# A change to a kernel

A Trainium2 kernel in raw Bass. Each change is traced through the code before it is run; then its result is given, and at the end why.

## The inputs

From the reference program:

~~~python
D_MODEL = 1024
BATCH = 1
SEQ = 1024
DEPTH = 1
GRID_W = 64
CONV_W = 512
CONV_K = 3
N_HEADS = 8
HEAD_DIM = 64
ATTN_W = N_HEADS * HEAD_DIM
WIN_R = 8
WIN_C = 16
Q_ROWS = 8
Q_COLS = 16
K_COLS = 32
N_CBLK = GRID_W // Q_COLS
NEG_INF = -1e30
N_BRANCH = 2
PROJ_W = 3 * CONV_W + 3 * ATTN_W + N_BRANCH * D_MODEL
N_EXPERTS = 32
TOP_K = 4
D_EXPERT = D_MODEL
SWIGLU_ALPHA = 1.702
SWIGLU_LIMIT = 7.0
MOE_BLOCK = 128
NORM_EPS = 1e-6
kernel_name = "hybrid_shortconv_natten_moe_block"
_drawn_inputs = setup_inputs
def setup_inputs(seed: int = 0) -> dict:
    key = jax.random.key(seed)
    ks = jax.random.split(key, 20)
    f32 = jnp.float32
    nrm = lambda k, shape, scale: jax.random.normal(k, shape, f32) * scale
    L, D, E, F = DEPTH, D_MODEL, N_EXPERTS, D_EXPERT
    return {
        'x': nrm(ks[0], (BATCH, SEQ, D), 1.0),
        'norm_mix': 1.0 + nrm(ks[1], (L, D), 0.01),
        'w_in': nrm(ks[2], (L, D, PROJ_W), D ** -0.5),
        'conv_w': nrm(ks[3], (L, CONV_K, CONV_W), CONV_K ** -0.5),
        'w_out_conv': nrm(ks[4], (L, CONV_W, D), CONV_W ** -0.5),
        'q_norm': 1.0 + nrm(ks[5], (L, HEAD_DIM), 0.01),
        'k_norm': 1.0 + nrm(ks[6], (L, HEAD_DIM), 0.01),
        'rpb': nrm(ks[7], (L, N_HEADS, 2 * WIN_R - 1, 2 * WIN_C - 1), 0.02),
        'w_out_attn': nrm(ks[8], (L, ATTN_W, D), ATTN_W ** -0.5),
        'w_o': nrm(ks[9], (L, D, D), D ** -0.5),
        'norm_ffn': 1.0 + nrm(ks[10], (L, D), 0.01),
        'w_router': nrm(ks[11], (L, D, E), D ** -0.5),
        'b_router': nrm(ks[12], (L, E), 0.01),
        'w_gate': nrm(ks[13], (L, E, D, F), D ** -0.5),
        'b_gate': nrm(ks[14], (L, E, F), 0.01),
        'w_up': nrm(ks[15], (L, E, D, F), D ** -0.5),
        'b_up': nrm(ks[16], (L, E, F), 0.01),
        'w_down': nrm(ks[17], (L, E, F, D), F ** -0.5),
        'b_down': nrm(ks[18], (L, E, D), 0.01),
    }
def setup_inputs(seed=0):
    import zlib
    import numpy as np
    out = dict(_drawn_inputs(seed))
    spreads = {}
    factors = {'q_norm': 7.264,
     'k_norm': 8.0,
     'rpb': 17.458,
     'b_gate': 8.0,
     'b_up': 21.606,
     'b_down': 8.0}
    for name, (base, spread) in spreads.items():
        noise = np.random.default_rng([zlib.crc32(name.encode()), seed]).standard_normal(out[name].shape)
        drawn = base * np.exp(spread * noise) if base else spread * noise
        out[name] = __import__('jax').numpy.asarray(drawn.astype(out[name].dtype))
    for name, factor in factors.items():
        out[name] = (out[name] * factor).astype(out[name].dtype)
    return out
~~~

## The kernel

This version passes the check below. Parts that the changes do not touch are left out, as marked.

~~~python
from contextlib import ExitStack
import numpy as np
import concourse.bass as bass
from concourse import mybir
F32 = mybir.dt.float32
F32R = mybir.dt.float32r
BF16 = mybir.dt.bfloat16
I32 = mybir.dt.int32
U32 = mybir.dt.uint32
ALU = mybir.AluOpType
ACT = mybir.ActivationFunctionType
AX = mybir.AxisListType
P = 128
D = 1024
# ... lines 15 to 31 left out
MAX_PASSES = E + S * TOPK // SLOTS
NT = MAX_PASSES + 4
DUMMY = S
ROWS_OUT = S + 2 * P
EPS = 1e-6
LIMIT, ALPHA = 7.0, 1.702
GU_CHUNKS = 8
D_CHUNKS = 4
PASS_CHUNKS = GU_CHUNKS + D_CHUNKS
CH = 2048
RING = 6
NSLOT = PASS_CHUNKS
SPLIT = 6
QD = 256
QT = 32
MSLOT = 4
# ... lines 48 to 53 stand in the diff
    flat = pad.reshape(HEADS, -1)
    q = np.arange(P)
    start = (7 - q // QC) * 63 + 15 - q % QC
    windows = flat[:, start[:, None] + np.arange(WIN)[None, :]]
    return {
        "x": a["x"][0], "nmix": cols(a["norm_mix"][0]), "w_in": a["w_in"][0],
        "convw": np.ascontiguousarray(a["conv_w"][0].reshape(3, 4, P).transpose(2, 0, 1).reshape(P, 12)),
        "w_oc": a["w_out_conv"][0],
        "qkgain": np.stack([np.tile(a["k_norm"][0], 2), np.tile(a["q_norm"][0], 2)], 1),
        "windows": np.ascontiguousarray(windows), "w_oa": a["w_out_attn"][0], "w_o": a["w_o"][0],
        "nffn": a["norm_ffn"], "nffnc": cols(a["norm_ffn"][0]), "w_r": a["w_router"][0], "b_r": a["b_router"],
        "w_gate": a["w_gate"][0], "b_gate": a["b_gate"][0], "w_up": a["w_up"][0], "b_up": a["b_up"][0],
        "w_down": a["w_down"][0], "b_down": a["b_down"][0],
    }
def window_masks():
    out = np.zeros((P, 2, 3, KR, KC), np.float32)
    q = np.arange(P)
    for rb in range(2):
        r = 8 * rb + q // QC
        rs = np.clip(r - WIN_R // 2, 0, ROWS - WIN_R)
        kr = ROW_BASE[rb] + np.arange(KR)
        row_ok = (kr[None] >= rs[:, None]) & (kr[None] < rs[:, None] + WIN_R)
        for cb in (0, 1, 3):
            c = QC * cb + q % QC
            cs = np.clip(c - WIN_C // 2, 0, GRID_W - WIN_C)
            kc = COL_BASE[cb] + np.arange(KC)
            col_ok = (kc[None] >= cs[:, None]) & (kc[None] < cs[:, None] + WIN_C)
            ok = row_ok[:, :, None] & col_ok[:, None, :]
            out[:, rb, COL_VAR[cb]] = np.where(ok, 0.0, BIG)
    return out.reshape(P, 6 * KEYS)
def build(nc, A, out):
    ctx = ExitStack()
    with ctx:
        def sem(name):
            return ctx.enter_context(nc.semaphore(name))
# ... lines 89 to 129 left out
        table = sb("table", [1, 2 * NT + 1], I32)
# ... lines 131 to 244 left out
        w_hi = sb("w_hi", [P, SPLIT, CH], F32R, where=moe)
# ... lines 246 to 263 left out
        consts_in = sem("consts_in"); masks_in = sem("masks_in")
        tile_hi = sem("tile_hi"); tile_lo = sem("tile_lo"); front_hi_ok = sem("front_hi_ok"); front_lo_ok = sem("front_lo_ok")
        made = sem("made")
        pool_c = sem("pool_c")
        zero_out = sem("zero_out")
        x_in = [sem(f"x_in{i}") for i in range(2)]
        w_in = [sem(f"w_in{i}") for i in range(MSLOT)]
        xsq = sem("xsq"); xvar = sem("xvar"); xrs = sem("xrs"); xnorm = sem("xnorm")
        xtr = sem("xtr"); xev = sem("xev")
        proj = sem("proj")
        qsq = sem("qsq"); qred = sem("qred"); qvar = sem("qvar"); qrs = sem("qrs"); qnorm = sem("qnorm"); qtr = sem("qtr"); qev = sem("qev")
        gain_ok = sem("gain_ok"); gain_in = sem("gain_in")
        vev = sem("vev"); v_moved = sem("v_moved")
        win_in = sem("win_in"); bias_ok = sem("bias_ok")
        sc = sem("sc"); smin = sem("smin"); sexp = sem("sexp"); sinv = sem("sinv"); snorm = sem("snorm")
        ptr = sem("ptr"); pev = sem("pev"); pvd = sem("pvd"); oev = sem("oev")
        uev = sem("uev"); cmul = sem("cmul"); cconv = sem("cconv"); bmul = sem("bmul")
        mtile = sem("mtile"); msig = sem("msig"); h_hi_ok = sem("h_hi_ok"); h_lo_ok = sem("h_lo_ok"); gate_hi_ok = sem("gate_hi_ok"); gate_lo_ok = sem("gate_lo_ok"); mmul = sem("mmul"); madd = sem("madd"); mhi = sem("mhi"); mixd = sem("mixd")
        yo_hi_ok = sem("yo_hi_ok"); yo_lo_ok = sem("yo_lo_ok"); merge_hi_ok = sem("merge_hi_ok"); merge_lo_ok = sem("merge_lo_ok"); wo_hi_ok = sem("wo_hi_ok"); wo_lo_ok = sem("wo_lo_ok")
        e_mm = sem("e_mm"); xe_in = [sem(f"xe_in{i}") for i in range(2)]; e_x1 = sem("e_x1"); e_sq = sem("e_sq"); e_var = sem("e_var"); e_rs = sem("e_rs")
        e_xn = sem("e_xn"); e_tr = sem("e_tr"); e_ht = sem("e_ht"); e_pt = sem("e_pt"); e_cp = sem("e_cp"); fold_ok = sem("fold_ok"); e_lg = sem("e_lg"); e_lc = sem("e_lc"); e_mx = sem("e_mx"); e_ix = sem("e_ix")
        x1_out = [sem(f"x1_out{i}") for i in range(2)]; h2_out = [sem(f"h2_out{i}") for i in range(2)]
        f_dve = sem("f_dve"); f_nm = sem("f_nm"); f_exp = sem("f_exp"); f_pe = sem("f_pe"); f_bf = sem("f_bf"); f_gate = sem("f_gate"); f_slot = sem("f_slot"); f_col = sem("f_col"); f_row = sem("f_row"); table_ok = sem("table_ok"); f_first = sem("f_first"); f_num = sem("f_num")
# ... lines 287 to 293 stand in the diff
        g_xtr = sem("g_xtr"); g_xhi = sem("g_xhi"); g_xlo = sem("g_xlo")
        g_base = sem("g_base"); g_col = sem("g_col"); g_pick = sem("g_pick"); g_imm = sem("g_imm"); g_ich = sem("g_ich"); g_rows = sem("g_rows")
        g_shift = sem("g_shift"); g_copy = sem("g_copy"); g_free = sem("g_free")
        g_gat = sem("g_gat"); g_gatb = sem("g_gatb"); g_sc = sem("g_sc"); g_scb = sem("g_scb")
        held = sem("held")
        items = []
        wk = A["w_in"].rearrange("(k p) n -> p k n", p=P)
        for c0 in (2560, 2048, 1536):
            for kh in range(2):
                items.append([(wk[:, 4 * kh:4 * kh + 4, c0:c0 + 512], 0, 4, 512)])
        for j in range(4):
            items.append([(wk[:, :, P * j:P * j + P], 0, 8, P), (wk[:, :, 1024 + P * j:1024 + P * j + P], 1024, 8, P)])
            items.append([(wk[:, :, 512 + P * j:512 + P * j + P], 0, 8, P)])
        woc = A["w_oc"].rearrange("(k p) n -> p k n", p=P)
        woa = A["w_oa"].rearrange("(k p) n -> p k n", p=P)
# ... lines 309 to 316 left out
        for n, it in enumerate(items):
# ... lines 318 to 345 left out
        def chunk_at(p, c0):
            return 12 * p + c0, c0 % NSLOT, c0 % SPLIT, p + c0 // NSLOT
        def raw_of(c0):
            slot = c0 % NSLOT
            return ring[:, slot, :] if slot < RING else late_raw[:, slot - RING, :]
        def lo_of(c0):
            slot = NSLOT - 1 if c0 == 0 else c0 % NSLOT
            return ring_lo[:, slot, :] if slot < RING else late_lo[:, slot - RING, :]
        def hold(e, s, value):
            e.wait_ge(s, value)
            e.sem_inc(held, 1)
        block = ctx.enter_context(nc.Block())
        @block.sync
        def _(e):
# ... lines 360 to 372 left out
            for j, b in enumerate(("b_gate", "b_up", "b_down")):
# ... lines 374 to 403 left out
            wg = A["w_gate"].rearrange("e (k p) n -> p e k n", p=P)
            wu = A["w_up"].rearrange("e (k p) n -> p e k n", p=P)
            wd = A["w_down"].rearrange("e (k p) n -> p e k n", p=P)
            def load_gate_up(p, c0, k, ex):
                _, slot, _, _ = chunk_at(p, c0)
                for j, w in enumerate((wg, wu)):
                    src = w[:, bass.ds(ex, 1), k:k + 1, :].rearrange("p e k n -> p (e k n)")
                    e.dma_start(raw_of(c0)[:, D * j:D * j + D], src).then_inc(g_w[slot], 16)
# ... lines 412 to 430 left out
            def load_down(p, c0, c, ex):
                _, slot, _, _ = chunk_at(p, c0)
                for j in range(2):
                    src = wd[:, bass.ds(ex, 1), 2 * c + j:2 * c + j + 1, :].rearrange("p e k n -> p (e k n)")
                    e.dma_start(raw_of(c0)[:, D * j:D * j + D], src).then_inc(g_w[slot], 16)
            def load_bias_gu(ex):
                e.dma_start(brow_gu[0:3, :].rearrange("i (j n) -> i j n", j=2),
                            bias_parts[0:2, :, bass.ds(ex, 1), :].rearrange("j i e n -> i j (e n)")).then_inc(g_bgu, 16)
                for i in range(1, 4):
                    e.dma_start(brow_gu[QT * i:QT * i + 3, 512 * i:512 * i + 512],
                                bias_parts[i // 2, :, bass.ds(ex, 1), 512 * (i % 2):512 * (i % 2) + 512].rearrange("i e n -> i (e n)")).then_inc(g_bgu, 16)
            def load_bias_d(ex):
                e.dma_start(brow_d[0:3, :], bias_parts[2, :, bass.ds(ex, 1), :].rearrange("i e n -> i (e n)")).then_inc(g_bd, 16)
                e.dma_start(brow_d[QT:QT + 3, 512:D], bias_parts[2, :, bass.ds(ex, 1), 512:D].rearrange("i e n -> i (e n)")).then_inc(g_bd, 16)
            def room(p, c0):
                hold(e, g_chunk, 12 * p + (c0 - NSLOT + 1))
# ... lines 447 to 459 left out
            n_loop = e.value_load(table[0:1, 2 * NT:2 * NT + 1], min_val=1, max_val=MAX_PASSES - 1)
            ex1 = e.value_load(table[0:1, 1:2], min_val=0, max_val=E - 1)
            for k in range(4):
                if k == 3:
                    hold(e, g_chunk, 1)
                load_gate_up(0, 8 + k, k, ex1)
            def loads_of_pass(p, last):
                ex = e.value_load(table[0:1, bass.ds(p, 1)], min_val=0, max_val=E - 1)
                exn = e.value_load(table[0:1, bass.ds(p + 1, 1)], min_val=0, max_val=E - 1)
# ... lines 469 to 481 left out
                else:
                    exnn = e.value_load(table[0:1, bass.ds(p + 2, 1)], min_val=0, max_val=E - 1)
# ... lines 484 to 489 left out
            exl = e.value_load(table[0:1, bass.ds(n_loop + 1, 1)], min_val=0, max_val=E - 1)
            hold(e, g_chunk, 12 * n_loop + 20)
# ... lines 492 to 496 left out
        def _(e):
            e.sem_inc(g_free, 1)
# ... lines 499 to 536 left out
            for hp in range(HEADS // 2):
# ... lines 538 to 542 left out
                for v in range(6):
                    rb, cv = v // 3, v % 3
                    r0, c0 = (4, 0)[rb], (16, 8, 0)[cv]
                    for i in range(2):
# ... lines 547 to 550 left out
                        e.tensor_tensor(bias[:, 2 * (v % 3) + i, :].rearrange("p (r c) -> p r c", r=KR),
                                        masks[:, v, :].rearrange("p (r c) -> p r c", r=KR),
                                        win[:, i, r0:r0 + KR, c0:c0 + KC], ALU.subtract).then_inc(bias_ok, 1)
# ... lines 554 to 557 left out
            def first_rest(h):
                e.wait_ge(g_hi, 1)
                cols = slice(D * h, D * h + D)
                e.tensor_tensor(lo_of(0)[:, cols], raw_of(0)[:, cols], w_hi[:, 0, cols].bitcast(F32), ALU.subtract).then_inc(first_lo, 1)
# ... lines 562 to 571 left out
            def pick_tokens(n, many=TT):
                hold(e, g_col, n)
                hold(e, g_imm, n)
                for t in range(many):
                    e.tensor_scalar(pick[:, t, :], iota_bf[:, :], slot_col[:, t, :], None, ALU.is_equal).then_inc(g_pick, 1)
            def gather(n, first):
                hold(e, g_rows, n + 1)
                if not first:
                    hold(e, g_xtr, n)
                e.indirect_dma_start(out=xg[:, :], out_offset=None, in_=h2_rows,
                                     in_offset=bass.IndirectOffsetOnAxis(ap=idx_new[:, 0:1], axis=0)).then_inc(g_gat, 16)
                e.indirect_dma_start(out=xgb[:, :], out_offset=None, in_=h2_quarters,
                                     in_offset=bass.IndirectOffsetOnAxis(ap=idx_new[:, 1:2], axis=0)).then_inc(g_gatb, 16)
            def scatter(n1):
                hold(e, g_y, 2 * n1 + 2)
                e.indirect_dma_start(out=out, out_offset=bass.IndirectOffsetOnAxis(ap=idx_cur[:, 0:1], axis=0),
                                     in_=ys[:, :], in_offset=None, compute_op=ALU.add).then_inc(g_sc, 16)
                e.indirect_dma_start(out=out_quarters, out_offset=bass.IndirectOffsetOnAxis(ap=idx_cur[:, 1:2], axis=0),
                                     in_=ysb[:, :], in_offset=None, compute_op=ALU.add).then_inc(g_scb, 16)
            def scattered(n):
                hold(e, g_sc, 16 * n)
                hold(e, g_scb, 16 * n)
            e.wait_ge(made, 10)
            gather(0, True)
            gather(1, False)
            pick_tokens(2, 4)
            e.wait_ge(table_ok, 1)
            n_loop = e.value_load(table[0:1, 2 * NT:2 * NT + 1], min_val=1, max_val=MAX_PASSES - 1)
            with e.Fori(0, n_loop) as p:
                gather(p + 2, False)
# ... lines 602 to 607 stand in the diff
            for i in range(2):
                scatter(n_loop + i)
                scattered(n_loop + i)
                e.sem_inc(g_free, 1)
            hold(e, g_y, 2 * n_loop + 5)
            e.indirect_dma_start(out=out_quarters, out_offset=bass.IndirectOffsetOnAxis(ap=idx_cur[:, 1:2], axis=0),
                                 in_=ysb[:, :], in_offset=None, compute_op=ALU.add).then_inc(g_scb, 16)
            hold(e, g_y, 2 * n_loop + 6)
            e.indirect_dma_start(out=out, out_offset=bass.IndirectOffsetOnAxis(ap=idx_cur[:, 0:1], axis=0),
                                 in_=ys[:, :], in_offset=None, compute_op=ALU.add).then_inc(g_sc, 16)
            scattered(n_loop + 2)
        @block.scalar
        def _(e):
            e.sem_inc(g_warm, 1)
            e.sem_inc(g_y, 2)
# ... lines 623 to 786 left out
            def round_weights(p, c0, fresh):
                at, slot, hs, uses = chunk_at(p, c0)
                if not fresh:
                    e.wait_ge(g_chunk, at - SPLIT + 1)
                e.wait_ge(g_w[slot], 32 * uses + 32)
                e.activation(w_hi[:, hs, :], raw_of(c0), ACT.Copy).then_inc(g_hi, 1)
            def round_rows(n, hi, small, at, at_b):
                e.wait_ge(g_xtr, n + 1)
                e.activation(small[:, :, :].rearrange("p i t -> p (i t)"), bank[at_b][:, 0:PICKS], ACT.Copy)
                for i in range(2):
                    e.activation(hi[:, 4 * i:4 * i + 4, :], bank[at + i][:, :].rearrange("p (k t) -> p k t", k=4), ACT.Copy).then_inc(g_xhi, 1)
            def sigmoid(n, hb):
                hold(e, g_ev, 2 * n + 1)
                with e.If(hb > 0):
                    e.activation(stb[:, :], gtb[:, :], ACT.Sigmoid, scale=ALPHA)
                e.activation(st[:, :], gt[:, :], ACT.Sigmoid, scale=ALPHA).then_inc(g_sig, 1)
            def act_rows(n, hb, at, at_b, hi=aT_hi, small=aTb):
                hold(e, g_atr, n + 1)
                with e.If(hb > 0):
                    e.activation(small[:, :, :].rearrange("p i t -> p (i t)"), bank[at_b][:, 0:PICKS], ACT.Copy)
                for i in range(2):
                    e.activation(hi[:, 4 * i:4 * i + 4, :], bank[at + i][:, :].rearrange("p (k t) -> p k t", k=4), ACT.Copy).then_inc(g_ahi, 1)
            def y_out(n1, hb):
# ... lines 810 to 813 left out
                with e.If(hb > 0):
                    e.activation(ysb[:, :], bank[7][:, 0:QD], ACT.Copy, scale=gate_cur[:, 1:2])
                e.wait_ge(g_chunk, 12 * n1 + 8)
# ... lines 817 to 825 left out
            for k in range(MSLOT, SPLIT):
                round_weights(0, k, True)
            e.activation(warm[:, :], half[:, 0:1], ACT.Sigmoid)
            for k in range(SPLIT, GU_CHUNKS):
# ... lines 830 to 833 left out
            n_loop = e.value_load(table[0:1, 2 * NT:2 * NT + 1], min_val=1, max_val=MAX_PASSES - 1)
            hb0 = e.value_load(table[0:1, NT:NT + 1], min_val=0, max_val=1)
            round_weights(0, 8 + 1, False)
            sigmoid(0, hb0)
            with e.Fori(0, n_loop) as p:
                e.wait_ge(g_warm, 1 + p)
                e.activation(warm[:, :], half[:, 0:1], ACT.Sigmoid).then_inc(g_warm, 1)
                hb = e.value_load(table[0:1, bass.ds(p + NT, 1)], min_val=0, max_val=1)
                hbn = e.value_load(table[0:1, bass.ds(p + (NT + 1), 1)], min_val=0, max_val=1)
                round_weights(p, 8 + 2, False)
                with e.If(p > 0):
                    hbl = e.value_load(table[0:1, bass.ds(p + (NT - 1), 1)], min_val=0, max_val=1)
# ... lines 846 to 848 left out
                act_rows(p, hb, 4, 7)
# ... lines 850 to 858 left out
            hbl = e.value_load(table[0:1, bass.ds(n_loop + (NT - 1), 1)], min_val=0, max_val=1)
            hbm = e.value_load(table[0:1, bass.ds(n_loop + NT, 1)], min_val=0, max_val=1)
            hbe = e.value_load(table[0:1, bass.ds(n_loop + (NT + 1), 1)], min_val=0, max_val=1)
# ... lines 862 to 878 left out
            hold(e, g_d, n_loop + 3)
            with e.If(hbe > 0):
# ... lines 881 to 885 left out
        def _(e):
# ... lines 887 to 901 left out
            e.sem_inc(g_shift, 1)
            def row_terms():
# ... lines 904 to 921 left out
                e.tensor_tensor(row_step[:, 1:2], quarter[:, 3:4], row_base[:, 1:2], ALU.subtract).then_inc(rows_ok, 1)
            def moe_bias(i):
# ... lines 924 to 926 left out
                elif i < 4:
                    e.wait_ge(bias_dv, 2 * i - 1)
                    e.tensor_tensor(bias_rest, bias_in if i == 1 else bias_rest, bias_bf[i - 1], ALU.subtract).then_inc(bias_dv, 1)
                    e.wait_ge(bias_dv, 2 * i)
                    e.tensor_copy(bias_bf[i], bias_rest).then_inc(bias_dv, 1)
            def rest_of_front(it):
                e.wait_ge(front_hi_ok, it + 1)
                e.tensor_tensor(front_lo(it), ring[:, it % MSLOT, :], front_hi(it).bitcast(F32), ALU.subtract).then_inc(front_lo_ok, 1)
            def rest_of_tile(n):
                t, (hi, lo) = n % TT, front_tile(n)
                e.wait_ge(tile_hi, n)
                e.tensor_tensor(lo, hT[:, :, P * t:P * t + P], hi.bitcast(F32), ALU.subtract).then_inc(tile_lo, 1)
# ... lines 939 to 1043 left out
            def rest_of_gate_weights(n):
                e.wait_ge(gate_hi_ok, n + 1)
                s = (IT_MERGE + 2 * n) % MSLOT
                e.tensor_tensor(ring_lo[:, s, :], ring[:, s, :], gate_hi[:, n % 2, :].bitcast(F32), ALU.subtract).then_inc(gate_lo_ok, 1)
            def rest_of_merge_weights(n):
                e.wait_ge(merge_hi_ok, n + 1)
                s = (IT_MERGE + 2 * n + 1) % MSLOT
                e.tensor_tensor(ring_lo[:, s, 0:D], ring[:, s, 0:D], merge_hi[:, :].bitcast(F32), ALU.subtract).then_inc(merge_lo_ok, 1)
            def rest_of_rows_in(hf):
                if hf == 0:
                    e.wait_ge(proj, 3 * TT + 23)
                for k in range(KT):
                    e.wait_ge(h_hi_ok, 8 * hf + k + 1)
                    e.tensor_tensor(h_lo[hf][:, k, :], hT[:, k, HALF[hf]], h_hi[hf][:, k, :].bitcast(F32), ALU.subtract).then_inc(h_lo_ok, 1)
            def rest_of_branches(hf):
                for k in range(KT):
                    e.wait_ge(yo_hi_ok, 8 * hf + k + 1)
                    branch = (ypre, oT)[k // 4]
                    e.tensor_tensor(yo_lo[hf][:, k, :], branch[:, k % 4, HALF[hf]], yo_hi[hf][:, k, :].bitcast(F32), ALU.subtract).then_inc(yo_lo_ok, 1)
            def rest_of_out_weights(j):
                e.wait_ge(wo_hi_ok, j + 1)
                s = (IT_WO + j) % MSLOT
                if j < 2:
                    e.tensor_tensor(ring_lo[:, s, :], ring[:, s, :], gate_hi[:, j, :].bitcast(F32), ALU.subtract).then_inc(wo_lo_ok, 1)
                else:
                    e.tensor_tensor(ring_lo[:, s, :].rearrange("p (a n) -> p a n", a=4), ring[:, s, :].rearrange("p (a n) -> p a n", a=4),
                                    wo_hi_late[:, 4 * j - 8:4 * j - 4, :].bitcast(F32), ALU.subtract).then_inc(wo_lo_ok, 1)
# ... lines 1071 to 1075 left out
            for n in range(16):
# ... lines 1077 to 1093 left out
                e.tensor_tensor(mixed_lo[hf][:, d, :], tmp[2], mixed_hi[:, d, HALF[hf]].bitcast(F32), ALU.subtract).then_inc(mixd, 1)
# ... lines 1095 to 1130 left out
            def gates_of(t):
# ... lines 1132 to 1138 left out
                link(e.tensor_tensor(gsm[:, 1, :, :], gsm[:, 0, :, :], rows_bf[:, t:t + 2, :, 3], ALU.subtract))
                link(e.tensor_copy(rows_bf[:, t:t + 2, :, 4], gsm[:, 1, :, :]))
                link(e.tensor_tensor(rows_bf[:, t:t + 2, :, 5], gsm[:, 1, :, :], rows_bf[:, t:t + 2, :, 4], ALU.subtract))
                e.sem_inc(f_gate, 1)
# ... lines 1143 to 1192 left out
            def row_numbers(n, at):
                e.wait_ge(g_imm, n + 1)
                k = 4 * (n - 1)
                e.tensor_copy(islot[:, :], bank[at][:, 0:12]).then_inc(g_ich, 1)
# ... lines 1197 to 1208 left out
                e.sem_inc(g_ich, 1)
            def rest_of_weights(p, c0):
                at, slot, hs, _ = chunk_at(p, c0)
                e.wait_ge(g_hi, at + 1)
                e.tensor_tensor(lo_of(c0), raw_of(c0), w_hi[:, hs, :].bitcast(F32), ALU.subtract).then_inc(g_lo, 1)
            def small_taken(b, groups):
                with e.If(b > 0):
                    hold(e, g_small, groups)
            def rest_of_rows(n, hi, lo, at):
                e.wait_ge(g_xhi, 2 * n + 2)
                for i in range(2):
                    e.tensor_tensor(lo[:, 4 * i:4 * i + 4, :], bank[at + i][:, :].rearrange("p (k t) -> p k t", k=4),
                                    hi[:, 4 * i:4 * i + 4, :].bitcast(F32), ALU.subtract).then_inc(g_xlo, 1)
            def slots_of(n, ex):
# ... lines 1223 to 1225 left out
                e.tensor_scalar(slot_col[:, :, :], slot_of[:, :, bass.ds(ex, 1)], base[:, 0:1], None, ALU.add).then_inc(g_col, 1)
            def evacuate(n, hb, chunks):
                hold(e, g_gu, n + 1)
                with e.If(hb > 0):
# ... lines 1230 to 1232 left out
                e.wait_ge(g_chunk, chunks)
                e.tensor_scalar(ut[:, :], psum[:, D:2 * D], LIMIT, -LIMIT, ALU.min, ALU.max).then_inc(g_ev, 1)
            def swiglu(n, hb):
                hold(e, g_sig, n + 1)
                with e.If(hb > 0):
                    e.tensor_tensor(stb[:, :], gtb[:, :], stb[:, :], ALU.mult)
                e.tensor_tensor(st[:, :], gt[:, :], st[:, :], ALU.mult).then_inc(g_mul, 1)
                hold(e, g_mul, n + 1)
                with e.If(hb > 0):
                    e.scalar_tensor_tensor(out=utb[:, :], in0=utb[:, :], scalar=1.0, in1=stb[:, :], op0=ALU.add, op1=ALU.mult)
                e.scalar_tensor_tensor(out=ut[:, :], in0=ut[:, :], scalar=1.0, in1=st[:, :], op0=ALU.add, op1=ALU.mult).then_inc(g_act, 1)
            def rest_of_act(n, at, hi=aT_hi, lo=aT_lo):
                e.wait_ge(g_ahi, 2 * n + 2)
                for i in range(2):
                    e.tensor_tensor(lo[:, 4 * i:4 * i + 4, :], bank[at + i][:, :].rearrange("p (k t) -> p k t", k=4),
                                    hi[:, 4 * i:4 * i + 4, :].bitcast(F32), ALU.subtract).then_inc(g_alo, 1)
# ... lines 1249 to 1279 left out
            e.sem_inc(g_lo, 1)
# ... lines 1281 to 1287 left out
            link(e.tensor_tensor(pexc[:, :], pinc, npass[:, :], ALU.subtract))
# ... lines 1289 to 1301 left out
            link(e.tensor_scalar(table[:, 0:NT], bank[3][0:1, 0:NT], float(E - 1), None, ALU.min))
            link(e.tensor_copy(table[:, NT:2 * NT], bank[3][0:1, P:P + NT]))
            link(e.tensor_scalar(table[:, 2 * NT:], pinc[0:1, E - 1:E], -2.0, None, ALU.add))
            e.sem_inc(table_ok, 1)
# ... lines 1306 to 1314 left out
            ex1 = e.value_load(table[0:1, 1:2], min_val=0, max_val=E - 1)
# ... lines 1316 to 1318 left out
            hb0 = e.value_load(first_b[0:1, 0:1], min_val=0, max_val=1)
            small_taken(hb0, 1)
            rest_of_weights(0, 1)
# ... lines 1322 to 1324 left out
            for k in range(2, 4):
                rest_of_weights(0, k)
            small_taken(hb0, 2)
            rest_of_weights(0, 4)
            ex2 = e.value_load(table[0:1, 2:3], min_val=0, max_val=E - 1)
            slots_of(2, ex2)
            first_picks(2, range(4, TT))
            for k in range(5, GU_CHUNKS):
                rest_of_weights(0, k)
            n_loop = e.value_load(table[0:1, 2 * NT:2 * NT + 1], min_val=1, max_val=MAX_PASSES - 1)
            hb1 = e.value_load(table[0:1, NT + 1:NT + 2], min_val=0, max_val=1)
            with e.If(hb1 < 1):
                rest_of_weights(0, 8)
            rest_of_rows(1, xT_hi, xT_lo, 4)
            evacuate(0, hb0, GU_CHUNKS)
            with e.If(hb1 > 0):
                hold(e, g_small, 3)
                rest_of_weights(0, 8)
            row_numbers(2, 7)
            with e.Fori(0, n_loop) as p:
                hb = e.value_load(table[0:1, bass.ds(p + NT, 1)], min_val=0, max_val=1)
                hbn = e.value_load(table[0:1, bass.ds(p + (NT + 1), 1)], min_val=0, max_val=1)
                hb2 = e.value_load(table[0:1, bass.ds(p + (NT + 2), 1)], min_val=0, max_val=1)
                exn = e.value_load(table[0:1, bass.ds(p + 3, 1)], min_val=0, max_val=E - 1)
                slots_of(p + 3, exn)
                for k in range(1, 4):
                    rest_of_weights(p, 8 + k)
                swiglu(p, hb)
                small_taken(hbn, 3 * p + 4)
                rest_of_weights(p, 8 + 4)
                for k in range(5, 7):
                    rest_of_weights(p, 8 + k)
                rest_of_act(p, 4)
                for k in range(7, GU_CHUNKS):
                    rest_of_weights(p, 8 + k)
                small_taken(hb, 3 * p + 5)
# ... lines 1361 to 1368 stand in the diff
                rest_of_weights(p, 12 + 8)
                row_numbers(p + 3, 3)
            hbm = e.value_load(table[0:1, bass.ds(n_loop + NT, 1)], min_val=0, max_val=1)
            hbe = e.value_load(table[0:1, bass.ds(n_loop + (NT + 1), 1)], min_val=0, max_val=1)
            for k in range(1, 4):
                rest_of_weights(n_loop, 8 + k)
            swiglu(n_loop, hbm)
            small_taken(hbe, 3 * n_loop + 4)
            for k in range(4, 7):
                rest_of_weights(n_loop, 8 + k)
            rest_of_act(n_loop, 4)
            rest_of_weights(n_loop, 8 + 7)
            small_taken(hbm, 3 * n_loop + 5)
            for c in range(2):
                rest_of_weights(n_loop, 16 + c)
            evacuate(n_loop + 1, hbe, 12 * n_loop + 16)
            rest_of_weights(n_loop, 16 + 2)
            swiglu(n_loop + 1, hbe)
            rest_of_weights(n_loop, 16 + 3)
# ... lines 1388 to 1390 left out
            for c in range(4, 8):
                rest_of_weights(n_loop, 16 + c)
            shift_rows(n_loop + 1, True)
        @block.tensor
        def _(e):
            e.sem_inc(g_d, 1)
# ... lines 1397 to 1413 left out
            for g in range(3):
                for t in range(TT):
# ... lines 1416 to 1425 left out
                    for k in range(KT):
                        it, at = 2 * g + k // 4, 512 * (k % 4)
                        if n == 0:
                            if k % 4 == 0:
                                wait_item(e, it)
                            ins = e.matmul(bank[0][:, :], hT[:, k, 0:P], ring[:, it, at:at + 512], start=(k == 0), stop=(k == KT - 1))
                        else:
# ... lines 1433 to 1435 left out
                            w_up, w_rest = front_hi(it)[:, at:at + 512], front_lo(it)[:, at:at + 512]
                            e.matmul(bank[n % 2][:, :], hi[:, k, :], w_up, start=(k == 0), stop=False)
                            e.matmul(bank[n % 2][:, :], hi[:, k, :], w_rest, start=False, stop=False)
                            ins = e.matmul(bank[n % 2][:, :], lo[:, k, :], w_up, start=False, stop=(k == KT - 1))
# ... lines 1440 to 1504 left out
            def parts(dst, w_up, w_rest, up, rest, start, stop):
                e.matmul(dst, w_up, up, start=start, stop=False)
                e.matmul(dst, w_up, rest, start=False, stop=False)
                return e.matmul(dst, w_rest, up, start=False, stop=stop)
            for n in range(16):
# ... lines 1510 to 1519 left out
                for g in range(2):
                    if n == 0 and g == 1:
                        e.wait_ge(bmul, 8)
                    for k in range(KT):
                        if d == 0 and g == 0:
                            e.wait_ge(h_lo_ok, 8 * hf + k + 1)
                        at = 1024 * g + P * k
                        ins = parts(bank[b0 + g][:, :], gate_hi[:, n % 2, at:at + P], ring_lo[:, (IT_MERGE + 2 * n) % MSLOT, at:at + P],
# ... lines 1528 to 1532 left out
                for g in range(2):
                    for k in range(4):
                        if d == 0:
                            e.wait_ge(yo_lo_ok, 8 * hf + 4 * g + k + 1)
                        at = 512 * g + P * k
                        ins = parts(bank[b0 + 2 + g][:, :], merge_hi[:, at:at + P], ring_lo[:, (IT_MERGE + 2 * n + 1) % MSLOT, at:at + P],
# ... lines 1539 to 1578 left out
            def out_products(t, i, ks):
                for k in ks:
                    j, at = k // 2, D * (k % 2) + 512 * i
# ... lines 1582 to 1584 left out
                    w_up = gate_hi[:, j, at:at + 512] if j < 2 else wo_hi_late[:, 2 * k - 8 + i, :]
                    w_rest = ring_lo[:, (IT_WO + j) % MSLOT, at:at + 512]
                    dst, hi = bank[2 * (t % 2) + i][:, :], mixed_hi[:, k, P * t:P * t + P]
                    e.matmul(dst, hi, w_up, start=(k == 0), stop=False)
                    e.matmul(dst, hi, w_rest, start=False, stop=False)
                    ins = e.matmul(dst, lo, w_up, start=False, stop=(k == KT - 1))
# ... lines 1591 to 1623 left out
            def first_sums(c0, dst):
                for b in range(2):
                    for t in range(TT):
                        ins = e.matmul(dst[:, 3 * b:3 * b + 3], pick[:, t, P * b:P * b + P], rows_bf[:, t, 0, c0:c0 + 3],
# ... lines 1628 to 1637 left out
            def slot_rows(n, ex, at, opens=None):
                e.wait_ge(g_pick, TT * n + TT)
                e.wait_ge(g_rows, n)
                for b in range(2):
                    for t in range(TT):
                        ins = e.matmul(bank[at][:, 6 * b:6 * b + 6], pick[:, t, P * b:P * b + P],
                                       rows_bf[:, t, bass.ds(ex, 1), :].rearrange("p e c -> p (e c)"), start=(t == 0), stop=(t == TT - 1))
                        if opens is not None and b == 0 and t == 0:
                            ins.then_inc(opens, 1)
                return ins
            def rows_transpose(n, at, at_b):
                e.wait_ge(g_gat, 16 * n + 16)
                e.wait_ge(g_gatb, 16 * n + 16)
                if at == 0:
                    e.wait_ge(g_ev, 2 * n)
                for k in range(KT):
                    e.transpose(bank[at + k // 4][:, P * (k % 4):P * (k % 4) + P], xg[:, P * k:P * k + P], ident[:, :])
# ... lines 1655 to 1657 left out
            def product(dst, hi, lo, w_up, w_rest, start, stop):
                e.matmul(dst, hi, w_up, start=start, stop=False)
                e.matmul(dst, hi, w_rest, start=False, stop=False)
                return e.matmul(dst, lo, w_up, start=False, stop=stop)
            def landed_chunks(p, c0s):
                for c0 in c0s:
                    _, slot, _, uses = chunk_at(p, c0)
                    e.wait_ge(g_w[slot], 32 * uses + 32)
            def small_gate_up(p, c0, ks, b, rows, small=xTb, evacuated=None, ends=False):
                with e.If(b > 0):
                    if evacuated is not None:
                        e.wait_ge(g_ev, evacuated)
                    landed_chunks(p, range(c0, c0 + len(ks)))
                    hold(e, g_xhi, rows)
                    for i, k in enumerate(ks):
                        pair = raw_of(c0 + i).rearrange("p (g n) -> p g n", g=2)
# ... lines 1674 to 1676 left out
            def small_down(p, c0, b, rows, dst, small=aTb):
                with e.If(b > 0):
                    landed_chunks(p, range(c0, c0 + D_CHUNKS))
                    hold(e, g_ahi, rows)
                    for k in range(KT):
                        off = D * (k % 2)
                        for j in range(4):
                            e.matmul(dst[QT * j:QT * j + QT, 0:QD], small[:, k % 2, QT * (k // 2):QT * (k // 2) + QT],
                                     raw_of(c0 + k // 2)[:, off + QD * j:off + QD * j + QD], start=(k == 0), stop=False)
            def gate_up(p, c0, k, hi=xT_hi, lo=xT_lo, halves=False, aside=None, signals_small=False, numbers=None):
                at, _, hs, _ = chunk_at(p, c0)
                e.wait_ge(g_hi, at + 1)
                for i in range(3):
                    if halves and i == 2:
                        e.wait_ge(g_ev, 2 * p + 2)
                    e.matmul(bank[i][:, :], hi[:, k, :], w_hi[:, hs, 512 * i:512 * i + 512], start=(k == 0), stop=False)
                for i in range(3):
                    e.matmul(bank[i][:, :], lo[:, k, :], w_hi[:, hs, 512 * i:512 * i + 512], start=False, stop=False)
                if numbers is not None:
                    e.wait_ge(g_rows, numbers)
                e.matmul(bank[3][:, :], hi[:, k, :], w_hi[:, hs, 1536:2048], start=(k == 0), stop=False)
                e.matmul(bank[3][:, :], lo[:, k, :], w_hi[:, hs, 1536:2048], start=False, stop=False)
                if aside:
                    aside()
                if hi is aT_hi and k == 0:
                    e.wait_ge(first_lo, 2)
                e.wait_ge(g_lo, at + 1)
                for i in range(4):
                    ins = e.matmul(bank[i][:, :], hi[:, k, :], lo_of(c0)[:, 512 * i:512 * i + 512], start=False, stop=(k == KT - 1))
                    if signals_small and i == 0:
                        ins.then_inc(g_small, 1)
                    if k == KT - 1 and i == 1:
                        ins.then_inc(g_gu, 1)
                ins.then_inc(g_chunk, 1)
            def gate_up_bias(n, b, ends=True):
                hold(e, g_bgu, 64 * n + 64)
                with e.If(b > 0):
                    for j in range(4):
                        e.matmul(bank[6][QT * j:QT * j + QT, :].rearrange("p (g n) -> p g n", g=2), ones_bf[0:3, 0:QT],
                                 gu_bias[:, :, QD * j:QD * j + QD], start=False, stop=ends)
                for i in range(4):
                    e.matmul(bank[i][:, :], ones_bf[QT * i:QT * i + 3, :], brow_gu[QT * i:QT * i + 3, 512 * i:512 * i + 512], start=False, stop=False)
            def act_transpose(n, hb, at, at_b):
                e.wait_ge(g_act, n + 1)
                hold(e, g_y, 2 * n + 2)
                with e.If(hb > 0):
                    for i in range(2):
                        e.transpose(bank[at_b][:, P * i:P * i + P], utb[:, P * i:P * i + P], ident[:, :])
# ... lines 1725 to 1731 stand in the diff
                for k, h, at0 in halves:
                    e.matmul(bank[4 + h][:, :], aT_hi[:, k, :], w_hi[:, hs, at0:at0 + 512], start=(k == 0), stop=False)
                for k, h, at0 in halves:
                    e.matmul(bank[4 + h][:, :], aT_lo[:, k, :], w_hi[:, hs, at0:at0 + 512], start=False, stop=False)
# ... lines 1736 to 1741 stand in the diff
                    if signals_small and n == 0:
                        ins.then_inc(g_small, 1)
                    if last and h == 0:
                        ins.then_inc(g_d, 1)
                ins.then_inc(g_chunk, 1)
            def down_bias(n, b):
                hold(e, g_bd, 32 * n + 32)
                with e.If(b > 0):
                    for j in range(4):
                        e.matmul(bank[7][QT * j:QT * j + QT, 0:QD], ones_bf[0:3, 0:QT], brow_d[0:3, QD * j:QD * j + QD], start=False, stop=True)
                for h in range(2):
                    e.matmul(bank[4 + h][:, :], ones_bf[QT * h:QT * h + 3, :], brow_d[QT * h:QT * h + 3, 512 * h:512 * h + 512], start=False, stop=False)
            e.wait_ge(f_first, 1)
            hb0 = e.value_load(first_b[0:1, 0:1], min_val=0, max_val=1)
# ... lines 1756 to 1764 left out
            for k in range(GU_CHUNKS):
                if k % 4 == 0:
                    e.wait_ge(g_xlo, 1 + k // 4)
                gate_up(0, k, k, aT_hi, aT_lo, aside=first_small_and_bias if k == 0 else second_small if k == 3 else None, signals_small=k in (0, 3))
                if k == 0:
                    ex1 = e.value_load(table[0:1, 1:2], min_val=0, max_val=E - 1)
                    slot_rows(1, ex1, 7).then_inc(g_imm, 1)
                if k == 5:
                    hb1 = e.value_load(table[0:1, NT + 1:NT + 2], min_val=0, max_val=1)
                if k == 6:
                    rows_transpose(1, 4, 7)
            n_loop = e.value_load(table[0:1, 2 * NT:2 * NT + 1], min_val=1, max_val=MAX_PASSES - 1)
            ex2 = e.value_load(table[0:1, 2:3], min_val=0, max_val=E - 1)
            e.wait_ge(g_xhi, 4)
            small_gate_up(0, 8, range(4), hb1, 3, evacuated=1)
            slot_rows(2, ex2, 7, opens=g_small).then_inc(g_imm, 1)
            with e.Fori(0, n_loop) as p:
# ... lines 1782 to 1784 left out
                def load_flags():
                    flags["hbn"] = e.value_load(table[0:1, bass.ds(p + (NT + 1), 1)], min_val=0, max_val=1)
                    flags["hb"] = e.value_load(table[0:1, bass.ds(p + NT, 1)], min_val=0, max_val=1)
                    flags["hb2"] = e.value_load(table[0:1, bass.ds(p + (NT + 2), 1)], min_val=0, max_val=1)
                def third_expert():
                    flags["ex3"] = e.value_load(table[0:1, bass.ds(p + 3, 1)], min_val=0, max_val=E - 1)
                gate_up(p, 8, 0, halves=True, aside=load_flags, numbers=p + 3)
                hbn, hb, hb2 = flags["hbn"], flags["hb"], flags["hb2"]
                def second_rows():
                    small_gate_up(p, 12, range(4, KT), hbn, 2 * p + 3)
                def down_rows():
                    small_down(p, 16, hb, 2 * p + 1, bank[7])
                def next_rows():
                    small_gate_up(p, 20, range(4), hb2, 2 * p + 5)
                for k in range(1, GU_CHUNKS):
                    gate_up(p, 8 + k, k, aside={1: second_rows, 5: down_rows}.get(k), signals_small=k in (1, 5))
                    if k == 3:
                        act_transpose(p, hb, 4, 7)
# ... lines 1803 to 1809 stand in the diff
                        slot_rows(p + 3, flags["ex3"], 3).then_inc(g_imm, 1)
                        down_bias(p, hb)
            hbm = e.value_load(table[0:1, bass.ds(n_loop + NT, 1)], min_val=0, max_val=1)
            hbe = e.value_load(table[0:1, bass.ds(n_loop + (NT + 1), 1)], min_val=0, max_val=1)
            def last_act_transpose():
                hold(e, g_act, n_loop + 2)
                with e.If(hbe > 0):
                    for i in range(2):
                        e.transpose(bank[2][:, P * i:P * i + P], utb[:, P * i:P * i + P], ident[:, :])
                for k in range(KT):
                    ins = e.transpose(bank[k // 4][:, P * (k % 4):P * (k % 4) + P], ut[:, P * k:P * k + P], ident[:, :])
                ins.then_inc(g_atr, 1)
            def last_down():
                def part(c, h):
                    at, slot, hs, _ = chunk_at(n_loop, 20 + c)
                    if h == 0:
                        e.wait_ge(g_lo, at + 1)
                    for k in (2 * c, 2 * c + 1):
                        at0 = D * (k % 2) + 512 * h
                        product(bank[3 + 3 * h][:, :], xT_hi[:, k, :], xT_lo[:, k, :], w_hi[:, hs, at0:at0 + 512], lo_of(20 + c)[:, at0:at0 + 512], k == 0, False)
                def bias(h):
                    e.matmul(bank[3 + 3 * h][:, :], ones_bf[QT * h:QT * h + 3, :], brow_d[QT * h:QT * h + 3, 512 * h:512 * h + 512], start=False, stop=True).then_inc(g_d, 1)
                for c in range(2):
                    part(c, 0)
                    part(c, 1)
                part(2, 0)
                part(3, 0)
                hold(e, g_bd, 32 * n_loop + 64)
                with e.If(hbe > 0):
                    for j in range(4):
                        e.matmul(bank[2][QT * j:QT * j + QT, 0:QD], ones_bf[0:3, 0:QT], brow_d[0:3, QD * j:QD * j + QD], start=False, stop=True)
                bias(0)
                part(2, 1)
                part(3, 1)
# ... lines 1844 to 1853 left out
            for k in range(1, GU_CHUNKS):
                gate_up(n_loop, 8 + k, k, aside={1: last_second_rows, 5: last_down_rows}.get(k), signals_small=k in (1, 5))
# ... lines 1856 to 1858 left out
            hold(e, g_alo, 2 * n_loop + 2)
            for c in range(D_CHUNKS):
# ... lines 1861 to 1863 left out
                down(n_loop, 16 + c, c, aside=end_rows if c == 3 else None, signals_small=c == 3)
            hold(e, g_alo, 2 * n_loop + 4)
            last_down()
_INPUTS = ["x", "nmix", "w_in", "convw", "w_oc", "qkgain", "windows", "w_oa", "w_o", "nffn", "nffnc", "w_r", "b_r",
           "w_gate", "b_gate", "w_up", "b_up", "w_down", "b_down"]
def kernel(**inputs):
# ... lines 1870 to 1872 left out
    arrays = {n: np.ascontiguousarray(a) for n, a in layout(inputs).items()}
# ... lines 1874 to 1881 left out
~~~

## The check

Each version is built for the chip and then run in the instruction-level simulator with its race detector on. The run must end, and the outputs must be finite and agree with the reference within bounds. A version can fail by a data race, a semaphore race, a deadlock, NaN or inf, wrong values, a read of memory that it has not written, or a refusal by the build. The simulator fills memory that was never written with NaN and refuses most reads of bytes that still belong to an earlier tile. The race detector takes semaphore waits and drains, with what follows from them, as order. Queue order serves between TensorE's matmuls and transposes, except in the row-tile case below; on another engine it does not order a compute instruction's write after an earlier compute instruction's read, whatever the distance. It also counts as data races, when nothing orders them, two engines on one PSUM bank and 32-partition quadrant, reads included; two matmuls from different row tiles of one tiling mode into one bank and quadrant; and two Pool instructions in which different Q7 cores both read or both write the same 16 partitions, the cores being counted from each operand's start partition. A wait on an engine's compute instruction covers its earlier compute instructions. Most reads of SBUF or PSUM bytes last written under another tensor's name are refused, padding included.

## Change 1, to the kernel above

~~~diff
--- before.py
+++ after.py
@@ -48,6 +48,11 @@
 WIN = 15 * 63 + 48
 def layout(np_inputs):
     a = {k: np.asarray(v) for k, v in np_inputs.items()}
+    o = np.array([6, 7, 8, 9, 0, 1, 2, 3, 4, 5, 10, 11, 12, 13, 14, 15, 16, 17, 18, 19, 20, 21, 22, 23, 24, 25, 26, 28, 29, 30, 31, 27])
+    a["w_router"] = a["w_router"][:, :, o]
+    a["b_router"] = a["b_router"][:, o]
+    for k in ("w_gate", "b_gate", "w_up", "b_up", "w_down", "b_down"):
+        a[k] = a[k][:, o]
     cols = lambda v: np.ascontiguousarray(v.reshape(-1, P).T)
     pad = np.zeros((HEADS, 23, 63), np.float32)
     pad[:, 4:19, 16:47] = a["rpb"][0]
@@ -287,7 +292,7 @@
         bias_ld = sem("bias_ld"); bias_dv = sem("bias_dv"); bias_st = sem("bias_st"); rows_ok = sem("rows_ok")
         g_w = [sem(f"g_w{i}") for i in range(NSLOT)]
         first_lo = sem("first_lo")
-        g_warm = sem("g_warm"); g_hi = sem("g_hi"); g_lo = sem("g_lo"); g_chunk = sem("g_chunk"); g_small = sem("g_small")
+        g_warm = sem("g_warm"); g_hi = sem("g_hi"); g_lo = sem("g_lo"); g_chunk = sem("g_chunk"); g_small = sem("g_small"); g_lo_pool = sem("g_lo_pool")
         g_bgu = sem("g_bgu"); g_bd = sem("g_bd")
         g_gu = sem("g_gu"); g_ev = sem("g_ev"); g_sig = sem("g_sig"); g_mul = sem("g_mul"); g_act = sem("g_act")
         g_atr = sem("g_atr"); g_ahi = sem("g_ahi"); g_alo = sem("g_alo"); g_d = sem("g_d"); g_y = sem("g_y")
@@ -602,6 +607,11 @@
                 with e.If(p > 0):
                     scatter(p)
                 pick_tokens(p + 3)
+                hold(e, g_hi, 12 * p + 20)
+                hb = e.value_load(table[0:1, bass.ds(p + NT, 1)], min_val=0, max_val=1)
+                with e.If(hb > 0):
+                    hold(e, g_small, 3 * p + 5)
+                e.tensor_tensor(lo_of(19), raw_of(19), w_hi[:, 19 % SPLIT, :].bitcast(F32), ALU.subtract).then_inc(g_lo_pool, 1)
                 with e.If(p > 0):
                     scattered(p)
                 e.sem_inc(g_free, 1)
@@ -1361,8 +1371,8 @@
                 for c in range(2):
                     rest_of_weights(p, 16 + c)
                 evacuate(p + 1, hbn, 12 * p + 16)
-                for c in range(2, 4):
-                    rest_of_weights(p, 16 + c)
+                rest_of_weights(p, 16 + 2)
+                e.sem_inc(g_lo, 1)
                 rest_of_rows(p + 2, xT_hi, xT_lo, 0)
                 shift_rows(p, False)
                 small_taken(hb2, 3 * p + 6)
@@ -1725,7 +1735,7 @@
                 for k in range(KT):
                     ins = e.transpose(bank[at + k // 4][:, P * (k % 4):P * (k % 4) + P], ut[:, P * k:P * k + P], ident[:, :])
                 ins.then_inc(g_atr, 1)
-            def down(p, c0, c, aside=None, signals_small=False):
+            def down(p, c0, c, aside=None, signals_small=False, of_pool=None):
                 at, slot, hs, _ = chunk_at(p, c0)
                 e.wait_ge(g_hi, at + 1)
                 halves = [(k, h, D * (k % 2) + 512 * h) for k in (2 * c, 2 * c + 1) for h in range(2)]
@@ -1736,6 +1746,8 @@
                 if aside:
                     aside()
                 e.wait_ge(g_lo, at + 1)
+                if of_pool is not None:
+                    e.wait_ge(g_lo_pool, of_pool)
                 for n, (k, h, at0) in enumerate(sorted(halves, key=lambda part: part[1])):
                     last = k == KT - 1
                     ins = e.matmul(bank[4 + h][:, :], aT_hi[:, k, :], lo_of(c0)[:, at0:at0 + 512], start=False, stop=last)
@@ -1803,7 +1815,7 @@
                         gate_up_bias(p + 1, hbn)
                 e.wait_ge(g_alo, 2 * p + 2)
                 for c in range(D_CHUNKS):
-                    down(p, 16 + c, c, aside={1: third_expert, 2: next_rows}.get(c), signals_small=c == 2)
+                    down(p, 16 + c, c, aside={1: third_expert, 2: next_rows}.get(c), signals_small=c == 2, of_pool=p + 1 if c == 3 else None)
                     if c == 0:
                         rows_transpose(p + 2, 0, 2)
                     if c == 2:
~~~

### Trace

1. The hunks, in order.
- `layout`: an index list `o` reorders the expert axis of the router and of all expert weights and biases.
- New semaphore `g_lo_pool`.
- Pool loop: waits on `g_hi` and `g_small`, a `value_load` of `table`, and a subtract that writes `lo_of(19)` from `raw_of(19)` and `w_hi[:, 1, :]`, incrementing `g_lo_pool`.
- VectorE loop: `rest_of_weights(p, 19)` is removed, and a bare `e.sem_inc(g_lo, 1)` takes its place.
- `down`: optional wait on `g_lo_pool`.
- TensorE loop: `of_pool=p + 1` for `c == 3`.

2. The permutation. `o` lists 6-9, 0-5, 10-26, 28-31, 27, so 32 distinct values. `w_router` is (L, D, E) and is indexed on axis 2; the other arrays have E on axis 1. The relabelling is consistent, so the result is the same function. Only the order of the passes and the `hb` flags change.

3. Chunk 19. `chunk_at(p, 19)` gives `at = 12p + 19`, slot 7, `hs = 1`, `uses = p + 1`. Slot 7 is not below `RING = 6`, so the operands are `late_raw[:, 1, :]` and `late_lo[:, 1, :]`. All are in SBUF, and the operand forms equal those of `first_rest`, which stands in the same engine block. An fp32 subtract on 128 partitions has each Q7 core on its own 16 partitions, provided these tensors start at partition 0; `w_hi` is `[P, SPLIT, CH]`.

4. Inputs of the Pool subtract. `hold(e, g_hi, 12 * p + 20)` equals `at + 1`, the wait of the removed `rest_of_weights`: 20, 32, 44 for p = 0, 1, 2. ScalarE's increment follows its copy of chunk 19, which waited on `g_w[7] >= 32 * uses + 32`, so the DMA is ordered too. Is the earlier TensorE read of `late_lo[:, 1]` (chunk 12p + 7) finished? `round_weights` waited `g_chunk >= at - SPLIT + 1 = 12p + 14`, which covers chunk 12p + 7. `small_down` reads `raw_of(16..19)`; the new `hold(e, g_small, 3 * p + 5)` under `hb > 0` repeats VectorE's `small_taken(hb, 3 * p + 5)`. `table` is read after `wait_ge(table_ok, 1)`.

5. Consumers of the Pool subtract. `down(p, 19, 3)` waits `g_lo_pool >= p + 1` before reading `lo_of(19)`. One instruction per trip increments it: 1 at p = 0, `n_loop` at the last trip. The `g_chunk` increment for chunk 12p + 19 follows that wait, so the refill of `raw` slot 7 (`room`) and the overwrite of `w_hi` slot 1 (chunk 12p + 25 waits `g_chunk >= 12p + 20`) come after Pool's reads. The epilogue keeps `rest_of_weights(n_loop, 16 + 3)` on VectorE and passes no `of_pool`. This side is closed.

6. Deadlock? Pool now stops at `g_hi >= 12p + 20` before `sem_inc(g_free, 1)`. ScalarE's chunk 19 needs `g_chunk >= 12p + 14`, that is gate/up chunk k = 5 of the trip. That needs `act_transpose`, which holds on `g_y >= 2p + 2`, from `y_out` of the previous pass. `gather(p + 2)`, `scatter(p)` and `pick_tokens(p + 3)` are all issued before the new hold. The waiter on `g_free` is left out, so a cycle through it cannot be traced; the printed lines show none.

7. The count on `g_lo`. Chunk index `at` maps to value `at + 1`. In the passing code each in-loop increment rides on a subtract: chunk 12p + 16 gives 12p + 17, chunk 17 gives 12p + 18, chunk 18 gives 12p + 19, chunk 19 gives 12p + 20. The total per trip is still 12 after the change. The sources around chunk 18 are now:
`rest_of_weights(p, 16 + 2)`, which ends in `tensor_tensor(...).then_inc(g_lo, 1)`, followed directly by `e.sem_inc(g_lo, 1)`.
No wait stands between the two lines.

8. Can the bare increment land before the subtract completes? The Trainium skill, "PSUM — Partial Sum Buffer", states that a semaphore operation executes on the sequencer, which waits only for earlier instructions to be dispatched, so such an increment can fire while the engine instruction is in flight. The subtract covers 2048 fp32 elements with two SBUF inputs, about 2.3 µs by the `tensor_tensor` figure in the Trainium skill, "VectorE: DVE Perf Modes". The bare increment is therefore unordered with the subtract's completion increment and would normally come first.

9. The wait that depends on it. `down(p, 18, 2)` has `at = 12p + 18` and runs `e.wait_ge(g_lo, at + 1)`. At p = 0: after chunk 17, `g_lo = 18`. The wait is for 19. Either the subtract of chunk 18 or the bare `sem_inc` can lift the count to 19. At p = 1 the values are 30 and 31; at the last trip `12(n_loop - 1) + 19`. The pattern exists on every trip and `n_loop >= 1`.

10. Is there another line that closes it? Before the wait, `down` has `wait_ge(g_hi, 19)` and `aside()`, here `next_rows`, which waits on `g_w` and `g_xhi >= 2p + 5`. `g_xhi` comes from ScalarE's `round_rows`, which waits on TensorE's `g_xtr`, not on VectorE's chunk 18. `of_pool` is `None` for `c == 2`. `rows_transpose(p + 2, 0, 2)` waits `g_ev >= 2p + 4`, from `evacuate(p + 1, ...)`, which precedes the chunk 18 subtract. Nothing ties TensorE to the completion of that subtract apart from the ambiguous value 19.

11. The other bare increments. `hold` increments `held`, for which no printed line waits. The prologue's `e.sem_inc(g_lo, 1)` stands for chunk 0, ahead of the printed `rest_of_weights(0, 1)`, and the data of that chunk is covered by `first_lo`; its neighbours are left out. It does not bear on step 9.

12. Later waits. `down(p, 19, 3)` waits `g_lo >= 12p + 20`, which needs both increments and so is unambiguous. The removed block also carried VectorE's wait `g_hi >= 12p + 20`; `rest_of_rows` keeps its own `g_xhi` wait and the next `rest_of_weights(p, 20)` waits `g_hi >= 12p + 21`.

13. Weighing. The Pool side is ordered by `g_hi`, `g_small` and `g_lo_pool`. The fault is at chunk 18: the wait `g_lo >= 12p + 19` can be met by two different, unordered increments, on every trip from p = 0. Its consequence is an unordered TensorE read of `late_lo[:, 0]` against VectorE's write, a data race, but the ambiguous wait comes before that read and exists on every schedule. A deadlock through `g_free` is only possible and is not shown. The forecast is a semaphore race on `g_lo` in the first loop trip, with a data race report on `lo_of(18)` as the second candidate.

Verdict before the run: it fails with a semaphore race (chance of passing: 14 in 100).

### Result

The version failed with a semaphore race.

~~~text
SemaphoreRace: DVE (I-4336) increments semaphore 216:g_lo from 19 to 20 and is not ordered after PE (I-8954)'s wait for it >= 17, which can be met by DVE (I-4314) (incremented it to 17) and also by this update: on hardware the wait may pass after either.
~~~

## Trying a fix

Step 8 found the fault: I-4336 is the bare `e.sem_inc(g_lo, 1)`, moving 19 to 20. The message names chunk 16's wait (17, I-8954) rather than step 9's 19. One repair is to order that increment after VectorE's subtracts; a wait for 12p + 19 before it does so.

~~~diff
--- before.py
+++ after.py
@@ -1373,4 +1373,5 @@
                 evacuate(p + 1, hbn, 12 * p + 16)
                 rest_of_weights(p, 16 + 2)
+                e.wait_ge(g_lo, 12 * p + 19)
                 e.sem_inc(g_lo, 1)
                 rest_of_rows(p + 2, xT_hi, xT_lo, 0)
~~~

The new wait needs chunk 18's completion increment, which brings `g_lo` to 12p + 19, so the bare increment follows every subtract counted by the waits for 17, 18 and 19. The total stays twelve per trip. VectorE waits only for its own issued work, so no cycle arises there. What remains is the Pool side: its stop ahead of `g_free`, whose waiter is left out, could hide a second fault, though the printed lines show none. Chance of passing: 84 in 100.

The patched version passed the check.

The run confirms that ordering the bare increment behind `g_lo >= 12 * p + 19` removes the reported race and that no deadlock through `g_free` arose in the simulator; the patched version was not run on a chip. The patch cures the fault and keeps the Pool subtract. It gives up VectorE's early issue of what follows chunk 18. The wait and increment could also stand after `rest_of_rows(p + 2, xT_hi, xT_lo, 0)`; that form was not run.

## Why change 1 failed

The Trainium skill, "PSUM — Partial Sum Buffer", states that a semaphore operation on the sequencer waits only until earlier instructions are dispatched. Before the change each of these increments rode on a subtract and marked its completion. The bare increment is ordered neither after TensorE's wait for 17 nor after I-4314, the chunk 16 subtract that brought the count to 17. A chip would be harmed: the wait for 19 can pass while `lo_of(18)` is still being written (not run).

The trace in hindsight. Steps 7 and 8 decided it: they found the bare `sem_inc` and its missing order. Step 8 expected the bare increment normally to come first, and the message shows it landing second; the missing order is the fault either way. Step 9 chose a later wait than the one reported, against the same increment. Steps 6 and 11 rested on left-out lines (`g_free`'s waiter, the prologue increment's neighbours). The patched version keeps the Pool subtract and its holds, and it ran to the end. The second candidate, the unordered read of `lo_of(18)`, is closed there too: the bare increment comes after the wait for `12 * p + 19`, so the chunk 18 subtract alone can bring `g_lo` to that value.

To carry over. When work moves to another engine and a bare `sem_inc` keeps the old count, test that increment against every wait on the semaphore that is not yet ordered before it, earlier values included, because the sequencer can fire it while the preceding engine instruction is still running. It is safe for a wait when it is ordered after that wait, or after the increments that the wait counted; the patch uses the second way.
